# Start-up of the prepare phase: DMA queue assignment, order of the early transposes and row evacuations, and the engine split of the hH/hL rounding

A Trainium2 kernel in raw Bass, reviewed for correctness before it was run.

## The reference

~~~python
import jax, jax.numpy as jnp
from jax import lax
import numpy as np
D_MODEL = 1024
BATCH = 1
SEQ = 2048
DEPTH = 1
DEC_BATCH = 8
DEC_SEQ = 1
PAST_LEN = 4096
PAGE_SIZE = 128
HEAD_DIM = D_MODEL // 8
HEADS_PER_GROUP = 4
ATTN_PATTERNS = ((128, 1), (512, 4), (2048, 16))
N_ATTN_GROUPS = len(ATTN_PATTERNS)
QKV_WIDTH = N_ATTN_GROUPS * HEADS_PER_GROUP * HEAD_DIM
ATTN_WIDTH = HEADS_PER_GROUP * HEAD_DIM
POOL_WINDOWS = (2, 4, 8, 16)
N_POOL_GROUPS = len(POOL_WINDOWS)
POOL_GROUP_DIM = D_MODEL // 8
POOL_WIDTH = N_POOL_GROUPS * POOL_GROUP_DIM
POOL_STATE = max(POOL_WINDOWS) - 1
Q_BLOCK = 128
IN_WIDTH = 3 * QKV_WIDTH + ATTN_WIDTH + 2 * POOL_WIDTH + 2 * D_MODEL
EPS = 1e-6
kernel_name = 'dilated_attn_pool_gated_hybrid_step'
def rms_norm(x, gain):
    xf = x.astype(jnp.float32)
    return xf * lax.rsqrt(jnp.mean(xf * xf, axis=-1, keepdims=True) + EPS) * gain.astype(jnp.float32)
def mixer_inputs(x, c, norm_g, w_ada, b_ada, w_in, q_gain, k_gain):
    B, L, _ = x.shape
    shift, scale, gate = jnp.split(jax.nn.silu(c) @ w_ada + b_ada, 3, axis=-1)
    h = (rms_norm(x, norm_g) * (1.0 + scale[:, None].astype(jnp.float32))
         + shift[:, None].astype(jnp.float32)).astype(x.dtype)
    proj = h @ w_in
    sizes = (QKV_WIDTH, QKV_WIDTH, QKV_WIDTH, ATTN_WIDTH, POOL_WIDTH, POOL_WIDTH, D_MODEL, D_MODEL)
    cuts = [sum(sizes[:i + 1]) for i in range(len(sizes) - 1)]
    q, k, v, z_a, u_b, z_b, g_a, g_b = jnp.split(proj, cuts, axis=-1)
    heads = (B, L, N_ATTN_GROUPS, HEADS_PER_GROUP, HEAD_DIM)
    q = rms_norm(q.reshape(heads), q_gain[:, None, :]) * (HEAD_DIM ** -0.5)
    k = rms_norm(k.reshape(heads), k_gain[:, None, :])
    v = v.reshape(heads).astype(jnp.float32)
    return q, k, v, z_a, u_b, z_b, g_a, g_b, gate
def dilated_attn_prompt(q, k, v, window, dilation):
    B, L, H, E = q.shape
    n_back = window // dilation
    span = dilation * Q_BLOCK
    Lp = -(-L // span) * span
    M = Lp // dilation
    nb = M // Q_BLOCK
    def to_blocks(t):
        t = jnp.pad(t, ((0, 0), (0, Lp - L), (0, 0), (0, 0)))
        t = t.reshape(B, M, dilation, H, E).transpose(0, 2, 1, 3, 4)
        return t.reshape(B, dilation, nb, Q_BLOCK, H, E)
    def with_prev(t):
        prev = jnp.pad(t, ((0, 0), (0, 0), (1, 0), (0, 0), (0, 0), (0, 0)))[:, :, :nb]
        return jnp.concatenate([prev, t], axis=3)
    qb = to_blocks(q)
    kc = with_prev(to_blocks(k))
    vc = with_prev(to_blocks(v))
    s = jnp.einsum('brnqhe,brnkhe->brnhqk', qb, kc)
    i = jnp.arange(Q_BLOCK)[:, None]
    j = jnp.arange(2 * Q_BLOCK)[None, :]
    dist = Q_BLOCK + i - j
    blk = jnp.arange(nb)[:, None, None]
    valid = (dist >= 0) & (dist <= n_back) & ((blk > 0) | (j >= Q_BLOCK))
    s = jnp.where(valid[:, None], s, -jnp.inf)
    lse = jax.nn.logsumexp(s, axis=-1)
    p = jnp.exp(s - lse[..., None])
    o = jnp.einsum('brnhqk,brnkhe->brnqhe', p, vc)
    o = o.reshape(B, dilation, M, H, E).transpose(0, 2, 1, 3, 4).reshape(B, Lp, H, E)[:, :L]
    lse = lse.transpose(0, 1, 2, 4, 3).reshape(B, dilation, M, H).transpose(0, 2, 1, 3).reshape(B, Lp, H)[:, :L]
    return o, lse
def dilated_attn_sample(q, k_new, v_new, kv_buf, window, dilation):
    B, S, H, E = q.shape
    Lb = kv_buf.shape[1]
    n_back = window // dilation
    k_all = jnp.concatenate([kv_buf[:, :, 0].astype(jnp.float32), k_new], axis=1)
    v_all = jnp.concatenate([kv_buf[:, :, 1].astype(jnp.float32), v_new], axis=1)
    idx = Lb + jnp.arange(S)[:, None] - dilation * jnp.arange(n_back + 1)[None, :]
    valid = idx >= 0
    idx = jnp.maximum(idx, 0)
    kg = k_all[:, idx]
    vg = v_all[:, idx]
    s = jnp.einsum('bshe,bsjhe->bshj', q, kg)
    s = jnp.where(valid[:, None, :], s, -jnp.inf)
    lse = jax.nn.logsumexp(s, axis=-1)
    p = jnp.exp(s - lse[..., None])
    o = jnp.einsum('bshj,bsjhe->bshe', p, vg)
    keep = min(window, Lb + S)
    new_buf = jnp.stack([k_all, v_all], axis=2)[:, Lb + S - keep:].astype(kv_buf.dtype)
    return o, lse, new_buf
def combine_groups(outs, lses):
    o = jnp.stack(outs, axis=2)
    w = jax.nn.softmax(jnp.stack(lses, axis=2), axis=2)
    a = jnp.einsum('blgh,blghe->blhe', w, o)
    return a.reshape(a.shape[0], a.shape[1], ATTN_WIDTH)
def pool_mix(u_full, n_new, pos0, w_pool, b_pool, pool_scale):
    B, N, _ = u_full.shape
    u = u_full.astype(jnp.float32).reshape(B, N, N_POOL_GROUPS, POOL_GROUP_DIM)
    cs = jnp.cumsum(u, axis=1)
    pos = pos0 + jnp.arange(n_new)
    means = []
    for g, w in enumerate(POOL_WINDOWS):
        csg = cs[:, :, g]
        lag = jnp.pad(csg, ((0, 0), (w, 0), (0, 0)))[:, :N]
        wsum = (csg - lag)[:, N - n_new:]
        cnt = jnp.minimum(w, pos + 1).astype(jnp.float32)
        means.append(wsum / cnt[None, :, None])
    mixed = jnp.stack(means, axis=2) - u[:, N - n_new:]
    y = jnp.einsum('blgc,gcd->blgd', mixed, w_pool.astype(jnp.float32)) + b_pool.astype(jnp.float32)
    return y.reshape(B, n_new, POOL_WIDTH) * pool_scale.astype(jnp.float32)
def mixer_output(x, a, p, z_a, z_b, g_a, g_b, gate, w_a_out, w_b_out, w_out):
    ya = (a.astype(x.dtype) * jax.nn.silu(z_a)) @ w_a_out
    yb = (p.astype(x.dtype) * jax.nn.silu(z_b)) @ w_b_out
    m = jax.nn.sigmoid(g_a) * ya + jax.nn.sigmoid(g_b) * yb
    return x + gate[:, None] * (m @ w_out)
def layer_prompt(x, c, norm_g, w_ada, b_ada, w_in, q_gain, k_gain, w_pool, b_pool, pool_scale,
                 w_a_out, w_b_out, w_out):
    L = x.shape[1]
    q, k, v, z_a, u_b, z_b, g_a, g_b, gate = mixer_inputs(x, c, norm_g, w_ada, b_ada, w_in, q_gain, k_gain)
    outs, lses, kv_new = [], [], []
    for g, (window, dilation) in enumerate(ATTN_PATTERNS):
        o, lse = dilated_attn_prompt(q[:, :, g], k[:, :, g], v[:, :, g], window, dilation)
        outs.append(o)
        lses.append(lse)
        kv_new.append(jnp.stack([k[:, :, g], v[:, :, g]], axis=2)[:, L - min(window, L):].astype(x.dtype))
    a = combine_groups(outs, lses)
    p = pool_mix(u_b, L, 0, w_pool, b_pool, pool_scale)
    pool_new = u_b[:, max(L - POOL_STATE, 0):]
    y = mixer_output(x, a, p, z_a, z_b, g_a, g_b, gate, w_a_out, w_b_out, w_out)
    return y, kv_new[0], kv_new[1], kv_new[2], pool_new
def layer_sample(x, c, kv_w128, kv_w512, kv_w2048, pool_buf, norm_g, w_ada, b_ada, w_in, q_gain, k_gain,
                 w_pool, b_pool, pool_scale, w_a_out, w_b_out, w_out):
    S = x.shape[1]
    q, k, v, z_a, u_b, z_b, g_a, g_b, gate = mixer_inputs(x, c, norm_g, w_ada, b_ada, w_in, q_gain, k_gain)
    outs, lses, kv_new = [], [], []
    for g, ((window, dilation), buf) in enumerate(zip(ATTN_PATTERNS, (kv_w128, kv_w512, kv_w2048))):
        o, lse, nbuf = dilated_attn_sample(q[:, :, g], k[:, :, g], v[:, :, g], buf, window, dilation)
        outs.append(o)
        lses.append(lse)
        kv_new.append(nbuf)
    a = combine_groups(outs, lses)
    u_full = jnp.concatenate([pool_buf.astype(u_b.dtype), u_b], axis=1)
    p = pool_mix(u_full, S, PAST_LEN, w_pool, b_pool, pool_scale)
    pool_new = u_full[:, u_full.shape[1] - POOL_STATE:].astype(pool_buf.dtype)
    y = mixer_output(x, a, p, z_a, z_b, g_a, g_b, gate, w_a_out, w_b_out, w_out)
    return y, kv_new[0], kv_new[1], kv_new[2], pool_new
def setup_inputs(seed: int = 0) -> dict:
    key = jax.random.key(seed)
    ks = jax.random.split(key, 24)
    f32 = jnp.float32
    nrm = lambda k, shape, s: jax.random.normal(k, shape, f32) * s
    kv_shape = lambda w: (DEPTH, DEC_BATCH, min(w, PAST_LEN), 2, HEADS_PER_GROUP, HEAD_DIM)
    return {
        'x_prompt': nrm(ks[0], (BATCH, SEQ, D_MODEL), 1.0),
        'x_sample': nrm(ks[1], (DEC_BATCH, DEC_SEQ, D_MODEL), 1.0),
        'state_kv_w128': nrm(ks[2], kv_shape(ATTN_PATTERNS[0][0]), 1.0),
        'state_kv_w512': nrm(ks[3], kv_shape(ATTN_PATTERNS[1][0]), 1.0),
        'state_kv_w2048': nrm(ks[4], kv_shape(ATTN_PATTERNS[2][0]), 1.0),
        'state_pool': nrm(ks[5], (DEPTH, DEC_BATCH, POOL_STATE, POOL_WIDTH), 1.0),
        'c_prompt': nrm(ks[6], (BATCH, D_MODEL), 1.0),
        'c_sample': nrm(ks[7], (DEC_BATCH, D_MODEL), 1.0),
        'norm_g': 1.0 + nrm(ks[8], (DEPTH, D_MODEL), 0.02),
        'w_ada': nrm(ks[9], (DEPTH, D_MODEL, 3 * D_MODEL), D_MODEL ** -0.5),
        'b_ada': nrm(ks[10], (DEPTH, 3 * D_MODEL), 0.02),
        'w_in': nrm(ks[11], (DEPTH, D_MODEL, IN_WIDTH), D_MODEL ** -0.5),
        'q_gain': 1.0 + nrm(ks[12], (DEPTH, N_ATTN_GROUPS, HEAD_DIM), 0.02),
        'k_gain': 1.0 + nrm(ks[13], (DEPTH, N_ATTN_GROUPS, HEAD_DIM), 0.02),
        'w_pool': nrm(ks[14], (DEPTH, N_POOL_GROUPS, POOL_GROUP_DIM, POOL_GROUP_DIM), POOL_GROUP_DIM ** -0.5),
        'b_pool': nrm(ks[15], (DEPTH, N_POOL_GROUPS, POOL_GROUP_DIM), 0.02),
        'pool_scale': 1.0 + nrm(ks[16], (DEPTH, POOL_WIDTH), 0.02),
        'w_a_out': nrm(ks[17], (DEPTH, ATTN_WIDTH, D_MODEL), ATTN_WIDTH ** -0.5),
        'w_b_out': nrm(ks[18], (DEPTH, POOL_WIDTH, D_MODEL), POOL_WIDTH ** -0.5),
        'w_out': nrm(ks[19], (DEPTH, D_MODEL, D_MODEL), D_MODEL ** -0.5),
    }
def reference(x_prompt, x_sample, state_kv_w128, state_kv_w512, state_kv_w2048, state_pool,
              c_prompt, c_sample, norm_g, w_ada, b_ada, w_in, q_gain, k_gain, w_pool, b_pool,
              pool_scale, w_a_out, w_b_out, w_out):
    y_p, y_s = x_prompt, x_sample
    new_p = [[], [], [], []]
    new_s = [[], [], [], []]
    for l in range(DEPTH):
        y_p, *st_p = layer_prompt(y_p, c_prompt, norm_g[l], w_ada[l], b_ada[l], w_in[l], q_gain[l], k_gain[l],
                                  w_pool[l], b_pool[l], pool_scale[l], w_a_out[l], w_b_out[l], w_out[l])
        y_s, *st_s = layer_sample(y_s, c_sample, state_kv_w128[l], state_kv_w512[l], state_kv_w2048[l],
                                  state_pool[l], norm_g[l], w_ada[l], b_ada[l], w_in[l], q_gain[l], k_gain[l],
                                  w_pool[l], b_pool[l], pool_scale[l], w_a_out[l], w_b_out[l], w_out[l])
        for lst, s_ in zip(new_p, st_p):
            lst.append(s_)
        for lst, s_ in zip(new_s, st_s):
            lst.append(s_)
    kv128_p = jnp.stack(new_p[0])
    kv512_p = jnp.stack(new_p[1])
    kv2048_p = jnp.stack(new_p[2])
    pool_p = jnp.stack(new_p[3])
    kv128_s = jnp.stack(new_s[0])
    kv512_s = jnp.stack(new_s[1])
    kv2048_s = jnp.stack(new_s[2])
    pool_s = jnp.stack(new_s[3])
    return (y_p, y_s, kv128_p, kv512_p, kv2048_p, pool_p, kv128_s, kv512_s, kv2048_s, pool_s)
_drawn_inputs = setup_inputs
def setup_inputs(seed=0):
    import zlib
    import numpy as np
    out = dict(_drawn_inputs(seed))
    spreads = {}
    factors = {'norm_g': 3.421, 'q_gain': 8.0, 'k_gain': 4.5, 'b_pool': 8.0, 'pool_scale': 8.0}
    for name, (base, spread) in spreads.items():
        noise = np.random.default_rng([zlib.crc32(name.encode()), seed]).standard_normal(out[name].shape)
        drawn = base * np.exp(spread * noise) if base else spread * noise
        out[name] = __import__('jax').numpy.asarray(drawn.astype(out[name].dtype))
    for name, factor in factors.items():
        out[name] = (out[name] * factor).astype(out[name].dtype)
    return out
~~~

## The kernel before

This version passed the check below.

Parts that the change does not touch are left out, as marked.

~~~python
from contextlib import ExitStack
import concourse.bass as bass
from concourse import mybir
F32 = mybir.dt.float32
F32R = mybir.dt.float32r
ALU = mybir.AluOpType
ACT = mybir.ActivationFunctionType
AX = mybir.AxisListType
P = 128
D = 1024
KT = D // P
SEQ = 2048
NS = 8
TT = SEQ + NS
HEADS, GROUPS, E = 4, 3, 128
PATTERNS = ((128, 1), (512, 4), (2048, 16))
BLOCKS = SEQ // P
CH = 512
NCH = SEQ // CH
NBC = 5
BCH = -(-TT // NBC)
CQ, CK, CV, CZA, CU, CZB, CGA = 0, 1536, 3072, 4608, 5120, 5632, 6144
POOLS = (2, 4, 8, 16)
PADU = 16
NPS = 15
EPS = 1e-6
MASKED = -1e30
LEAD = 16
LEAD_DMA = 16
OW = E + 2
NO = GROUPS * HEADS
# ... lines 32 to 40 left out
def build(nc, x_prompt, x_sample, state_kv_w128, state_kv_w512, state_kv_w2048, state_pool, c_prompt, c_sample,
          norm_g, w_ada, b_ada, w_in, q_gain, k_gain, w_pool, b_pool, pool_scale, w_a_out, w_b_out, w_out,
          y_p, y_s, kv128_p, kv512_p, kv2048_p, pool_p, kv128_s, kv512_s, kv2048_s, pool_s):
    states = (state_kv_w128, state_kv_w512, state_kv_w2048)
    kv_p = (kv128_p, kv512_p, kv2048_p)
    kv_s = (kv128_s, kv512_s, kv2048_s)
    xp, yp = x_prompt[0], y_p[0]
    xs = x_sample.rearrange("b s d -> (b s) d")
    ys = y_s.rearrange("b s d -> (b s) d")
    w_in_v = w_in[0].rearrange("(k p) c -> p k c", p=P)
    o_dram = nc.dram_tensor("o_dram", [SEQ, NO, OW], F32, kind="Internal").ap()
    bT_dram = nc.dram_tensor("bT_dram", [4, P, TT], F32, kind="Internal").ap()
    gT_dram = nc.dram_tensor("gT_dram", [20, P, TT], F32, kind="Internal").ap()
    samp_dram = nc.dram_tensor("samp_dram", [NS, 3, NO, E], F32, kind="Internal").ap()
    gate_dram = nc.dram_tensor("gate_dram", [1 + NS, D], F32, kind="Internal").ap()
    snew_dram = nc.dram_tensor("snew_dram", [NS, HEADS, GROUPS], F32, kind="Internal").ap()
    pnew_dram = nc.dram_tensor("pnew_dram", [NS, HEADS, GROUPS], F32, kind="Internal").ap()
# ... lines 58 to 63 left out
    with whole:
        def scope(stack):
            def sb(name, shape, dt=F32, side=None):
                return stack.enter_context(nc.sbuf_tensor(name, shape, dt, side=side))
            def ps(name, shape, dt=F32):
                return stack.enter_context(nc.psum_tensor(name, shape, dt))
            def sem(name):
                one = nc.alloc_semaphore(name=name)
# ... lines 72 to 75 left out
        keep_sb, _, keep_sem = scope(whole)
        ident = keep_sb("ident", [P, P])
        vecT = keep_sb("vecT", [P, 40])
        aTs = keep_sb("aTs", [P, HEADS, NS])
        bulk = keep_sem("bulk")
        passed = {e.engine: keep_sem(f"passed{i}") for i, e in enumerate((nc.sync, nc.gpsimd, nc.vector))}
        late = keep_sem("late")
        big = ExitStack()
        whole.enter_context(big)
        big_sb, _, _ = scope(big)
        hH = big_sb("hH", [P, KT, TT], F32R)
        hL = big_sb("hL", [P, KT, TT], F32R)
        w_first = prepare(nc, scope, locals())
        end_phase()
        attend(nc, scope, locals())
        end_phase()
        ol, cw = branches(nc, scope, locals())
        end_phase()
        big.close()
        combine(nc, scope, locals())
def prepare(nc, scope, v):
    xp, xs, hH, hL, ident, vecT = v["xp"], v["xs"], v["hH"], v["hL"], v["ident"], v["vecT"]
    w_ada_v = v["w_ada"][0].rearrange("(k p) c -> p k c", p=P)
    gate_dram = v["gate_dram"]
    NC = 1 + NS
    XR, WR, SR = 8, 2, 3
    NX = SEQ // P
    NH = NCH * KT
    stack = ExitStack()
    with stack:
        sb, ps, sem = scope(stack)
        with ExitStack() as same_place:
            w_first = scope(same_place)[0]("w_first", [P, 3, KT, P])
        w_st0 = sb("w_st0", [P, KT, 512])
        rows = sb("rows", [40, P])
        c_in = sb("c_in", [NC, D])
        c_sig = sb("c_sig", [NC, D])
        scT = sb("scT", [P, KT, NC])
        b_gate = sb("b_gate", [NC, D])
        gate_sb = c_in
        rows_sb = c_sig
        w_st = [w_st0] + [sb(f"w_st{i}", [P, KT, 512]) for i in range(1, WR)]
        xt = [sb(f"xt{i}", [P, D]) for i in range(XR)]
        xst = sb("xst", [NS, D])
        junk = sb("junk", [P, D], mybir.dt.bfloat16)
        ss = sb("ss", [P, NX + 1])
        ms = sb("ms", [P, NX + 1])
        rs = sb("rs", [P, NX + 1])
        mhalf = sb("mhalf", [P, 1])
        addT = sb("addT", [P, KT, NC])
        scl1 = sb("scl1", [P, KT, NC])
        mulT = sb("mulT", [P, KT, NC])
        hst = [sb(f"hst{i}", [P, CH]) for i in range(SR)]
        hs_m = sb("hs_m", [P, KT, NS])
        hs_t = sb("hs_t", [P, KT, NS])
        ps_t = [ps(f"ps_t{i}", [P, CH]) for i in range(4)]
        ps_small = ps("ps_small", [P, 512])
        ps_mod = ps("ps_mod", [P, 512])
        ps_row = [ps(f"ps_row{i}", [P, 512]) for i in range(2)]
        mod = ps_mod[:, 0:2 * KT * NC].rearrange("p (f c) -> p f c", c=NC)
        cT = ps_small[:, 64:64 + KT * NC].rearrange("p (k c) -> p k c", c=NC)
        xsT = ps_small[:, 256:256 + KT * NS].rearrange("p (k c) -> p k c", c=NS)
        rows_in, c_landed, bg_landed, xs_landed = (sem(n) for n in ("rows_in", "c_landed", "bg_landed", "xs_landed"))
        w_landed = [sem(f"wa_landed{i}") for i in range(WR)]
        x_landed = [sem(f"x_landed{i}") for i in range(XR)]
        w_used, ident_zero, ident_ready, mhalf_ready = (sem(n) for n in ("wa_used", "ident_zero", "ident_ready", "mhalf_ready"))
        rows_T, vec_ready, c_sigm, c_silu, c_T, sc_ready = (sem(n) for n in ("rows_T", "vec_ready", "c_sigm", "c_silu", "c_T", "sc_ready"))
        mod_step, mod_ready, row_evac, mod_T, gate_ready = (sem(n) for n in ("mod_step", "mod_ready", "row_evac", "mod_T", "gate_ready"))
        squared, x_normed, xs_normed = (sem(n) for n in ("squared", "x_normed", "xs_normed"))
        mean_ready = [sem(n) for n in ("mean_ready", "mean_s_ready")]
        powered = [sem(n) for n in ("powered", "powered_s")]
        hT_done, h_mod, h_lo = (sem(n) for n in ("hT_done", "h_mod", "h_lo"))
        h_hi = {who: sem(f"h_hi_{who}") for who in ("act", "pool", "dve")}
        samp_T, samp_step, samp_hi, gate_stored, first_in = (sem(n) for n in ("samp_T", "samp_step", "samp_hi", "gate_stored", "first_in"))
        def squares_before(t):
            return t if t < 3 else t + 1
        HI = ("act", "pool", "dve", "act")
        def hi_count(who, n):
            return sum(HI[m % len(HI)] == who for m in range(n + 1))
        with nc.Block() as block:
            @block.sync
            def _(sp):
                sp.dma_start(rows[0:24, :], v["b_ada"][0].rearrange("(a b) -> a b", b=P)).then_inc(rows_in, 16)
                sp.dma_start(rows[24:32, :], v["norm_g"][0].rearrange("(a b) -> a b", b=P)).then_inc(rows_in, 16)
                sp.dma_start(rows[32:36, :], v["b_pool"][0]).then_inc(rows_in, 16)
                sp.dma_start(rows[36:40, :], v["pool_scale"][0].rearrange("(a b) -> a b", b=P)).then_inc(rows_in, 16)
                sp.dma_start(c_in[0:1, :], v["c_prompt"]).then_inc(c_landed, 16)
                sp.dma_start(c_in[1:NC, :], v["c_sample"]).then_inc(c_landed, 16)
                sp.dma_start(b_gate[:, :], v["b_ada"][0:1, 2 * D:3 * D].to_broadcast([NC, D])).then_inc(bg_landed, 16)
                sp.dma_start(xst[:, :], xs).then_inc(xs_landed, 16)
                def load_w(n):
                    if n >= WR:
                        sp.wait_ge(w_used, n - WR + 1)
                    sp.dma_start(w_st[n % WR][:, :, :], w_ada_v[:, :, n * 512:(n + 1) * 512]).then_inc(w_landed[n % WR], 16)
                def load_x(t):
                    if t >= XR:
                        sp.wait_ge(hT_done, ((t - XR) // 4 + 1) * KT)
                    sp.dma_start(xt[t % XR][:, :], xp[t * P:(t + 1) * P, :]).then_inc(x_landed[t % XR], 16)
                load_w(0)
                load_w(1)
                for t in range(3):
                    load_x(t)
                load_w(2)
                load_x(3)
                load_x(4)
                load_w(3)
                for t in range(5, XR):
                    load_x(t)
                load_w(4)
                load_w(5)
                for t in range(XR, NX):
                    load_x(t)
                sp.wait_ge(w_used, 5)
                for i, c0 in enumerate((CQ, CK, CV)):
                    sp.dma_start(w_first[:, i, :, :], v["w_in_v"][:, :, c0:c0 + P]).then_inc(first_in, 16)
                sp.wait_ge(first_in, 48)
                sp.wait_ge(gate_ready, 2)
                sp.dma_start(gate_dram, gate_sb[:, :]).then_inc(gate_stored, 16)
                sp.wait_ge(gate_stored, 16)
            @block.gpsimd
            def _(pool):
                nc.gpsimd.memset(ident[:, :], 0.0).then_inc(ident_zero, 1)
                nc.gpsimd.memset(mhalf[:, :], -0.5).then_inc(mhalf_ready, 1)
                pool.wait_ge(ident_zero, 1)
                nc.gpsimd.affine_select(out=ident[:, :], in_=ident[:, :], compare_op=ALU.not_equal, fill=1.0,
                                        base=0, pattern=[[-1, P]], channel_multiplier=1).then_inc(ident_ready, 1)
                pool.wait_ge(mhalf_ready, 1)
                def power(t):
                    rows_n = P if t < NX else NS
                    pool.wait_ge(mean_ready[t == NX], t + 1 if t < NX else 1)
                    nc.gpsimd.tensor_tensor(rs[0:rows_n, t:t + 1], ms[0:rows_n, t:t + 1], mhalf[0:rows_n, :],
                                            ALU.pow).then_inc(powered[t == NX], 1)
                for t in (*range(XR), NX):
                    power(t)
                for tc in range(NCH):
                    for k in range(KT):
                        n = tc * KT + k
                        if 0 < tc < NCH - 1 and k % 2 == 0:
                            power(4 * (tc + 1) + k // 2)
                        if HI[n % 4] == "pool":
                            pool.wait_ge(h_mod, n + 1)
                            nc.gpsimd.tensor_copy(hH[:, k, tc * CH:(tc + 1) * CH], hst[n % SR][:, :]).then_inc(h_hi["pool"], 1)
                    if tc == 0:
                        pool.wait_ge(samp_step, 2)
                        nc.gpsimd.tensor_copy(hH[:, :, SEQ:TT], hs_t[:, :, :]).then_inc(samp_hi, 1)
            @block.scalar
            def _(act):
                act.wait_ge(c_landed, 32)
                nc.scalar.activation(c_sig[:, :], c_in[:, :], ACT.Sigmoid).then_inc(c_sigm, 1)
                def square(t):
                    act.wait_ge(x_landed[t % XR], 16 * (t // XR) + 16)
                    if t:
                        act.wait_ge(squared, squares_before(t))
                    nc.scalar.activation(junk[:, :], xt[t % XR][:, :], ACT.Square, accum_out=ss[:, t:t + 1]).then_inc(squared, 1)
                for t in range(3):
                    square(t)
                act.wait_ge(xs_landed, 16)
                act.wait_ge(squared, 3)
                nc.scalar.activation(junk[0:NS, :], xst[:, :], ACT.Square, accum_out=ss[0:NS, NX:NX + 1]).then_inc(squared, 1)
                for t in range(3, XR):
                    square(t)
                act.wait_ge(mod_ready, 2)
                for tc in range(NCH):
                    for k in range(KT):
                        n = tc * KT + k
                        if 0 < tc < NCH - 1 and k % 2 == 0:
                            square(4 * (tc + 1) + k // 2)
                        act.wait_ge(hT_done, n + 1)
                        if n >= SR:
                            act.wait_ge(h_lo, n - SR + 1)
                        nc.scalar.activation(hst[n % SR][:, :], ps_t[n % 4][:, :], ACT.Identity, bias=addT[:, k, 0:1],
                                             scale=mulT[:, k, 0:1]).then_inc(h_mod, 1)
                        if HI[n % 4] == "act":
                            act.wait_ge(h_mod, n + 1)
                            nc.scalar.activation(hH[:, k, tc * CH:(tc + 1) * CH], hst[n % SR][:, :], ACT.Copy).then_inc(h_hi["act"], 1)
            @block.vector
            def _(dve):
                dve.wait_ge(rows_T, 1)
                nc.vector.tensor_copy(vecT[:, :], ps_small[:, 0:40]).then_inc(vec_ready, 1)
                dve.wait_ge(c_sigm, 1)
                nc.vector.tensor_tensor(c_sig[:, :], c_sig[:, :], c_in[:, :], ALU.mult).then_inc(c_silu, 1)
                dve.wait_ge(c_T, 1)
                nc.vector.tensor_copy(scT[:, :, :], cT).then_inc(sc_ready, 1)
                def normalise(t):
                    samp = t == NX
                    tile, rows_n = (xst, NS) if samp else (xt[t % XR], P)
                    dve.wait_ge(squared, 4 if samp else squares_before(t) + 1)
                    nc.vector.tensor_scalar(ms[0:rows_n, t:t + 1], ss[0:rows_n, t:t + 1], 1.0 / D, EPS,
                                            ALU.mult, ALU.add).then_inc(mean_ready[samp], 1)
                    dve.wait_ge(powered[samp], 1 if samp else t + 1)
                    nc.vector.tensor_scalar(tile[:, :], tile[:, :], rs[0:rows_n, t:t + 1], None,
                                            ALU.mult).then_inc(xs_normed if samp else x_normed, 1)
                def row_out(n):
                    dve.wait_ge(w_used, n + 1)
                    if n >= 2:
                        dve.wait_ge(mod_T, n - 1)
                    nc.vector.tensor_copy(rows_sb[:, (n % 2) * 512:(n % 2 + 1) * 512], ps_row[n % 2][0:NC, :]).then_inc(row_evac, 1)
                def gate_out(j):
                    dve.wait_ge(w_used, 5 + j)
                    cols = slice(j * 512, (j + 1) * 512)
                    nc.vector.tensor_tensor(gate_sb[:, cols], ps_row[j][0:NC, :], b_gate[:, cols], ALU.add).then_inc(gate_ready, 1)
                normalise(0)
                row_out(0)
                normalise(1)
                normalise(2)
                row_out(1)
                normalise(3)
                row_out(2)
                for t in range(4, XR - 1):
                    normalise(t)
                row_out(3)
                dve.wait_ge(mod_T, 4)
                dve.wait_ge(vec_ready, 1)
                nc.vector.tensor_tensor(addT[:, :, :], mod[:, 0:KT, :], vecT[:, 0:KT].unsqueeze(2).to_broadcast([P, KT, NC]),
                                        ALU.add).then_inc(mod_ready, 1)
                nc.vector.tensor_tensor(scl1[:, :, :], mod[:, KT:2 * KT, :],
                                        vecT[:, KT:2 * KT].unsqueeze(2).to_broadcast([P, KT, NC]), ALU.add).then_inc(mod_step, 1)
                dve.wait_ge(mod_step, 1)
                nc.vector.tensor_scalar(scl1[:, :, :], scl1[:, :, :], 1.0, None, ALU.add).then_inc(mod_step, 1)
                dve.wait_ge(mod_step, 2)
                nc.vector.tensor_tensor(mulT[:, :, :], scl1[:, :, :], vecT[:, 24:32].unsqueeze(2).to_broadcast([P, KT, NC]),
                                        ALU.mult).then_inc(mod_ready, 1)
                normalise(XR - 1)
                normalise(NX)
                dve.wait_ge(bg_landed, 16)
                for tc in range(NCH):
                    for k in range(KT):
                        n = tc * KT + k
                        cols = slice(tc * CH, (tc + 1) * CH)
                        if 0 < tc < NCH - 1 and k % 2 == 0:
                            normalise(4 * (tc + 1) + k // 2)
                        if HI[n % 4] == "dve":
                            dve.wait_ge(h_mod, n + 1)
                            nc.vector.tensor_copy(hH[:, k, cols], hst[n % SR][:, :]).then_inc(h_hi["dve"], 1)
                        dve.wait_ge(h_hi[HI[n % 4]], hi_count(HI[n % 4], n))
                        nc.vector.tensor_tensor(hL[:, k, cols], hst[n % SR][:, :], hH[:, k, cols].bitcast(F32),
                                                ALU.subtract).then_inc(h_lo, 1)
                    if tc == 0:
                        dve.wait_ge(mod_ready, 2)
                        dve.wait_ge(samp_T, 1)
                        nc.vector.tensor_tensor(hs_m[:, :, :], xsT, mulT[:, :, 1:NC], ALU.mult).then_inc(samp_step, 1)
                        dve.wait_ge(samp_step, 1)
                        nc.vector.tensor_tensor(hs_t[:, :, :], hs_m[:, :, :], addT[:, :, 1:NC], ALU.add).then_inc(samp_step, 1)
                    elif tc < NCH - 1:
                        gate_out(tc - 1)
                dve.wait_ge(samp_hi, 1)
                nc.vector.tensor_tensor(hL[:, :, SEQ:TT], hs_t[:, :, :], hH[:, :, SEQ:TT].bitcast(F32), ALU.subtract)
            @block.tensor
            def _(pe):
                pe.wait_ge(ident_ready, 1)
                pe.wait_ge(rows_in, 64)
                nc.tensor.transpose(ps_small[:, 0:40], rows[:, :], ident[0:40, 0:40]).then_inc(rows_T, 1)
                pe.wait_ge(c_silu, 1)
                for k in range(KT):
                    last = nc.tensor.transpose(cT[:, k, :], c_sig[:, k * P:(k + 1) * P], ident[0:NC, 0:NC])
                last.then_inc(c_T, 1)
                pe.wait_ge(sc_ready, 1)
                def row(n):
                    pe.wait_ge(w_landed[n % WR], 16 * (n // WR) + 16)
                    if n >= 2:
                        pe.wait_ge(row_evac, n - 1)
                    for k in range(KT):
                        last = nc.tensor.matmul(ps_row[n % 2][0:NC, :], scT[:, k, :], w_st[n % WR][:, k, :],
                                                start=(k == 0), stop=(k == KT - 1))
                    last.then_inc(w_used, 1)
                def row_T(n):
                    pe.wait_ge(row_evac, n + 1)
                    for f in range(4):
                        last = nc.tensor.transpose(mod[:, 4 * n + f, :], rows_sb[:, (n % 2) * 512 + f * P:(n % 2) * 512 + (f + 1) * P],
                                                   ident[0:NC, 0:NC])
                    last.then_inc(mod_T, 1)
                row(0)
# ... lines 348 to 353 left out
                row_T(3)
                for tc in range(NCH):
                    pe.wait_ge(x_normed, 4 * tc + 4)
                    for k in range(KT):
                        n = tc * KT + k
                        if n >= 4:
                            pe.wait_ge(h_mod, n - 3)
                        for i in range(4):
                            last = nc.tensor.transpose(ps_t[n % 4][:, i * P:(i + 1) * P],
                                                       xt[(4 * tc + i) % XR][:, k * P:(k + 1) * P], ident[:, :])
                        last.then_inc(hT_done, 1)
                    if tc == 0:
                        pe.wait_ge(xs_normed, 1)
                        for k in range(KT):
                            last = nc.tensor.transpose(xsT[:, k, :], xst[:, k * P:(k + 1) * P], ident[0:NS, 0:NS])
                        last.then_inc(samp_T, 1)
                    elif tc < NCH - 1:
                        row(3 + tc)
    return w_first
def branches(nc, scope, v):
    hH, hL, ident, vecT, aTs = (v[n] for n in ("hH", "hL", "ident", "vecT", "aTs"))
    w_in_v, bT_dram, gT_dram, bulk, late = (v[n] for n in ("w_in_v", "bT_dram", "gT_dram", "bulk", "late"))
    o_dram, samp_dram, snew_dram, pnew_dram, states = (v[n] for n in ("o_dram", "samp_dram", "snew_dram", "pnew_dram", "states"))
    pool_p, pool_s, state_pool = v["pool_p"][0, 0], v["pool_s"][0], v["state_pool"][0]
    PAIRS, NF = 4, 28
    SCORE0, SOFT0, VALUE0, END0 = 12, 20, 22, 26
    BH = NS * HEADS
    HE = HEADS * E
    stack = ExitStack()
    with stack:
# ... lines 384 to 400 left out
        with pooling:
            pool_sb, _, _ = scope(pooling)
            uT = pool_sb("uT", [P, PADU + TT], side="right")
            run = [pool_sb(f"run{i}", [P, PADU + SEQ], side="right") for i in range(2)]
            mixed = pool_sb("mixed", [P, TT], side="right")
            zS = pool_sb("zS", [P, TT], side="right")
        ol, cw = combine_tiles(sb)
        kt = [sb(f"kt{g}", [P, HE]) for g in range(GROUPS)]
# ... lines 409 to 442 left out
        def cols_of(c):
            return slice(c * BCH, min((c + 1) * BCH, TT))
        def width(c):
            return cols_of(c).stop - cols_of(c).start
# ... lines 447 to 452 left out
        def carried(g, b, which):
            W, d = PATTERNS[g]
            rows = states[g][0, bass.ds(b, 1), :, which, :, :].rearrange("o w h e -> (o w) (h e)")
            return strided(rows, 0, P, d)
        with nc.Block() as block:
            @block.sync
            def _(sp):
# ... lines 460 to 468 left out
                def keys(b):
                    for g in range(GROUPS):
# ... lines 471 to 473 left out
                        sp.dma_start(qb[g][:, :], samp_dram[bass.ds(b, 1), 0, g * HEADS:(g + 1) * HEADS, :].rearrange("o h e -> o (h e)")
                                     .to_broadcast([P, HE])).then_inc(q_landed[g], 16)
                def values(b, i):
                    for g in range(GROUPS):
# ... lines 478 to 495 left out
                for i in range(2):
                    sp.dma_start(ol[i][:, :, :], o_dram[i * P:(i + 1) * P, :, :]).then_inc(ol_landed, 16)
                rows = lambda ap: ap.rearrange("b n e -> b (n e)")
                sp.dma_start(rows(q_new[:, :, :]), rows(samp_dram[:, 0])).then_inc(qk_in, 16)
                sp.dma_start(rows(kv_new[:, :, :]), rows(samp_dram[:, 1])).then_inc(qk_in, 16)
                sp.wait_ge(snew_ready, 1)
                sp.dma_start(rows(kv_new[:, :, :]), rows(samp_dram[:, 2])).then_inc(vnew_in, 16)
                sp.dma_start(snew_dram.rearrange("b h g -> b (h g)"), snew[:, :, :].rearrange("b h g -> b (h g)")).then_inc(snew_out, 16)
                sp.wait_ge(snew_out, 16)
# ... lines 505 to 516 left out
                sp.wait_ge(out_stored[NBC - 1], LEAD_DMA + 16 * 4)
                sp.dma_start(zs[:, :, :], gT_dram[0:4, :, SEQ:TT].rearrange("f p t -> p f t")).then_inc(zs_in, 16)
                sp.wait_ge(p_ready, 2)
                sp.dma_start(pnew_dram.rearrange("b h g -> (b h) g"), pcn[:, :]).then_inc(pn_out, 16)
# ... lines 521 to 531 left out
                for i in range(2):
                    sp.wait_ge(b_stored[i], 16 * PAIRS * NBC // 2)
            @block.gpsimd
            def _(pool):
                nc.gpsimd.memset(uT[:, 0:PADU], 0.0).then_inc(pad_ready, 1)
                for t in range(PADU):
                    nc.gpsimd.memset(recip[:, t:t + 1], 1.0 / (t + 1)).then_inc(pad_ready, 1)
                def split_hi(n, slot, landed):
                    pool.wait_ge(w_landed[slot], landed)
                    pool.wait_ge(proj_done, after((n - 1) * NBC - 1))
                    apart(pool, v["passed"])
                    nc.gpsimd.tensor_copy(wH[slot][:, :, :], wst[slot][:, :, :]).then_inc(w_hi, 1)
                pool.wait_ge(w_hi, 1)
                split_hi(1, 1, 16)
# ... lines 546 to 549 left out
            def _(dve):
# ... lines 551 to 562 left out
                def windows(p):
# ... lines 564 to 568 left out
                    for s in range(p + 1):
                        shift = 1 << s
                        first += shift
                        dst = run[s % 2]
                        chained(nc.vector.tensor_tensor(dst[:, first:], src[:, first:PADU + SEQ], src[:, first - shift:PADU + SEQ - shift], ALU.add))
                        src = dst
                    nc.vector.scalar_tensor_tensor(mixed[:, w:SEQ], src[:, PADU + w:], 1.0 / w, uT[:, PADU + w:PADU + SEQ], ALU.mult, ALU.subtract)
                    chained(nc.vector.tensor_tensor(src[:, PADU:PADU + w], src[:, PADU:PADU + w], recip[:, 0:w], ALU.mult))
                    nc.vector.tensor_tensor(mixed[:, 0:w], src[:, PADU:PADU + w], uT[:, PADU:PADU + w], ALU.subtract)
                    nc.vector.tensor_copy(utail[:, p, :], uT[:, PADU + SEQ - NPS:]).then_inc(tail_saved, 1)
                    u_s = uT[:, PADU + SEQ:]
                    rows = spT[:, p, :].rearrange("p (b j) -> p b j", j=NPS)[:, :, NPS - (w - 1):]
# ... lines 581 to 646 left out
                nc.vector.tensor_tensor(diag[:, :, :], pn[:, :].unsqueeze(2).to_broadcast([NS, NO, NS]),
                                        ident[0:NS, 0:NS].unsqueeze(1).to_broadcast([NS, NO, NS]), ALU.mult).then_inc(diag_ready, 1)
                dve.wait_ge(pT_done, 1)
                nc.vector.tensor_copy(pT[:, :, :].rearrange("p g n -> p (g n)"), ppool[1][:, 0:GROUPS * BH]).then_inc(pT_ready, 1)
# ... lines 651 to 811 left out
def shifted_copy(eng, v, g, b, done, piece=0, pieces=1):
    W = PATTERNS[g][0]
# ... lines 814 to 821 left out
def attend(nc, scope, v):
    hH, hL, ident = v["hH"], v["hL"], v["ident"]
    w_in_v, o_dram, samp_dram, bulk = v["w_in_v"], v["o_dram"], v["samp_dram"], v["bulk"]
    SAMP = BLOCKS
    PAIR = 2
    UNITS = PAIR * GROUPS
    STEPS = UNITS * (BLOCKS + 1)
    NB = UNITS * BLOCKS
    ROUNDS = HEADS // PAIR
    plan = [(u, b, u * BLOCKS + b if b < BLOCKS else u) for u in range(UNITS) for b in range(BLOCKS + 1)]
    PIECES = 8
    PACE = STEPS // (NS // ROUNDS * PIECES)
    RKV, RQ, RT, RS, RO = 8, 2, 4, 2, 6
# ... lines 835 to 847 left out
    with stack:
# ... lines 849 to 895 left out
        with nc.Block() as block:
            @block.sync
            def _(sp):
                def load(r, u):
# ... lines 900 to 902 left out
                    for i, c0 in enumerate((CQ, CK, CV)):
                        sp.dma_start(wst[:, i, :, :], w_in_v[:, :, bass.ds(h * E + (c0 + g * HEADS * E), E)]).then_inc(w_landed, 16)
                sp.dma_start(gains[:, 0, :, :].rearrange("p g e -> p (g e)"), v["q_gain"].rearrange("o g e -> o (g e)").to_broadcast([P, GROUPS * E])).then_inc(gain_in, 16)
                sp.dma_start(gains[:, 1, :, :].rearrange("p g e -> p (g e)"), v["k_gain"].rearrange("o g e -> o (g e)").to_broadcast([P, GROUPS * E])).then_inc(gain_in, 16)
                sp.sem_inc(w_landed, 48)
                def body(r):
# ... lines 909 to 923 left out
            def _(pool):
                pool.sem_inc(w_hi, LEAD)
                pool.sem_inc(powered, LEAD)
                nc.gpsimd.memset(mask[:, :], 0.0).then_inc(mask_step, 1)
                nc.gpsimd.memset(mhalf[:, :], -0.5).then_inc(mhalf_ready, 1)
                pool.wait_ge(mask_step, 1)
                nc.gpsimd.affine_select(out=mask[:, 0:P], in_=mask[:, 0:P], compare_op=ALU.is_ge, fill=-MASKED,
# ... lines 931 to 934 left out
                def split_hi(u, slot, k):
# ... lines 936 to 938 left out
                    apart(pool, v["passed"])
                    nc.gpsimd.tensor_copy(three(wH[slot][:, k, :]), wst[:, :, k, :]).then_inc(w_hi, 1)
                def power(r, s):
                    n = r * STEPS + s
                    rows = P if plan[s][1] < BLOCKS else NS
                    pool.wait_ge(meaned, after(n))
                    nc.gpsimd.tensor_tensor(rs[0:rows, s % 2, :], ms[0:rows, s % 2, :], mhalf[0:rows, :], ALU.pow).then_inc(powered, 1)
                def body(r):
                    for s in range(STEPS):
# ... lines 948 to 953 left out
            def _(act):
# ... lines 955 to 962 left out
                def project_read(r, s):
# ... lines 964 to 970 left out
                    for i in range(2):
                        act.wait_ge(squared, after(2 * n + i - 1))
                        nc.scalar.activation(junk[0:rows, :], src[0:rows, i * P:(i + 1) * P], ACT.Square,
                                             accum_out=ss[0:rows, s % 2, i:i + 1]).then_inc(squared, 1)
                    if b < BLOCKS:
                        jj = r * NB + j
# ... lines 977 to 1052 left out
            def _(dve):
# ... lines 1054 to 1061 left out
                def mean(r, s):
# ... lines 1063 to 1067 left out
                    dve.wait_ge(powered, after(n - 1))
                    nc.vector.tensor_scalar(ms[0:rows, s % 2, :], ss[0:rows, s % 2, :], 1.0 / E, EPS, ALU.mult, ALU.add).then_inc(meaned, 1)
                def normalise(r, s):
                    u, b, j = plan[s]
# ... lines 1072 to 1131 left out
            def _(pe):
# ... lines 1133 to 1145 left out
                def transposes(r, s):
# ... lines 1147 to 1153 left out
                    nc.tensor.transpose(pqk[:, 0:P], qn[:, j % RQ, :], ident[:, :])
                    nc.tensor.transpose(pqk[:, P:2 * P], kv[:, j % RKV, 0, :], ident[:, :]).then_inc(t_done, 1)
                def scores(r, s):
                    u, b, j = plan[s]
# ... lines 1158 to 1164 left out
                    if prev:
                        nc.tensor.matmul(psc[j % 2][:, 0:P], qkT[:, j % RT, 0, :], qkT[:, (j - 1) % RT, 1, :], start=True, stop=True)
                    nc.tensor.matmul(psc[j % 2][:, P:2 * P], qkT[:, j % RT, 0, :], qkT[:, j % RT, 1, :], start=True, stop=True).then_inc(s_done, 1)
                def probs_T(r, s):
                    u, b, j = plan[s]
# ... lines 1170 to 1175 left out
                    if block_tokens(g, b)[2]:
                        nc.tensor.transpose(ppt[:, 0:P], pr[:, j % RS, 0:P], ident[:, :])
                    nc.tensor.transpose(ppt[:, P:2 * P], pr[:, j % RS, P:2 * P], ident[:, :]).then_inc(pt_done, 1)
                def values(r, s):
                    u, b, j = plan[s]
# ... lines 1181 to 1187 left out
                    if prev:
                        nc.tensor.matmul(po[j % 2][:, 0:E], prT[:, j % RS, 0:P], kv[:, (j - 1) % RKV, 1, :], start=True, stop=False)
                    nc.tensor.matmul(po[j % 2][:, 0:E], prT[:, j % RS, P:2 * P], kv[:, j % RKV, 1, :], start=not prev, stop=True).then_inc(pv_done, 1)
                def body(r):
                    for s in range(STEPS + 4):
# ... lines 1193 to 1203 left out
def combine(nc, scope, v):
# ... lines 1205 to 1208 left out
    NT, CW = 2, 2 * P
    CS = CW + NS
    NC = SEQ // CW
    RG, RA = 4, 4
    stack = ExitStack()
    with stack:
        sb, ps, sem = scope(stack)
        NW = 16
# ... lines 1217 to 1246 left out
        QC = D // 4
        pieces = [(slice(k, k + 4), slice(j * QC, (j + 1) * QC)) for j in range(4) for k in (0, 4)]
        pieces += [(slice(k, k + 2), slice(0, D)) for k in range(KT, NW, 2)]
        HI_AT = {1: (4,), 2: (5,), 3: (6, 7, 8), 4: (9,), 6: (10,), 7: (11,)}
        LO_AT = {1: (4,), 2: (5,), 3: (6, 7), 7: (10,), 8: (11,)}
        GROUPS_AT = ({KT - 1: 0}, {3: 0, KT - 1: 1}, {})
        POOLED = (8, 9)
# ... lines 1254 to 1264 left out
        with nc.Block() as block:
            @block.sync
            def _(sp):
# ... lines 1268 to 1303 left out
                gates(0, range(6, KT))
                sp.dma_start(gate_b[:, :], gate_dram[0:1, :].to_broadcast([P, D])).then_inc(gate_in, 16)
                def body(c, last, first=False):
                    for i in range(NT):
# ... lines 1308 to 1316 left out
                chunks(sp, body, lambda: body(0, False, True))
                sp.wait_ge(aT_gated, after(NC * NT - 1))
                sp.dma_start(ol[0][0:NS, :, :].rearrange("p n e -> p (n e)")[:, 0:D], xs).then_inc(samp_in, 16)
                sp.dma_start(ol[1][0:NS, :, :].rearrange("p n e -> p (n e)")[:, 0:D], gate_dram[1:1 + NS, :]).then_inc(samp_in, 16)
                sp.wait_ge(s_step, 4)
# ... lines 1322 to 1326 left out
            def _(pool):
                def split(c):
                    pool.wait_ge(pa_done, after(c * KT - 1))
                    pool.wait_ge(bl_in, c * 16 + 16)
                    apart(pool, v["passed"])
                    nc.gpsimd.tensor_copy(abH[:, 4:8, :], bl[:, :, :]).then_inc(ab_hi, 1)
                split(0)
                for i, n in enumerate(POOLED):
# ... lines 1335 to 1343 left out
            def _(act):
# ... lines 1345 to 1381 left out
                for i in range(NT):
                    act.wait_ge(y_out[i], LEAD_DMA + 16 * NC)
            @block.vector
            def _(dve):
# ... lines 1386 to 1546 left out
_INS = ["x_prompt", "x_sample", "state_kv_w128", "state_kv_w512", "state_kv_w2048", "state_pool", "c_prompt", "c_sample", "norm_g",
        "w_ada", "b_ada", "w_in", "q_gain", "k_gain", "w_pool", "b_pool", "pool_scale", "w_a_out", "w_b_out", "w_out"]
_OUTS = [(1, SEQ, D), (NS, 1, D), (1, 1, 128, 2, HEADS, E), (1, 1, 512, 2, HEADS, E), (1, 1, 2048, 2, HEADS, E), (1, 1, NPS, 512),
         (1, NS, 128, 2, HEADS, E), (1, NS, 512, 2, HEADS, E), (1, NS, 2048, 2, HEADS, E), (1, NS, NPS, 512)]
def kernel(**inputs):
# ... lines 1552 to 1557 left out
    for name in _INS:
        a = _np.ascontiguousarray(inputs[name])
        arrays[f"in_{name}_dram"] = a
        args.append(nc.dram_tensor(f"in_{name}_dram", a.shape, _mybir.dt.from_np(a.dtype), kind="ExternalInput").ap())
    for i, shape in enumerate(_OUTS):
        args.append(nc.dram_tensor(f"out_{i}_dram", shape, F32, kind="ExternalOutput").ap())
# ... lines 1564 to 1567 left out
~~~

## The change

Small loads (`rows`, `b_gate`, `xst`) move to the scalar queue, so the sync queue starts with `c_in`, `w_st` and `xt`. The `c` chain (sigmoid, silu, transpose, `scT`) now runs ahead of the `rows` transpose, which is only needed later for `vecT`. Rounding into `hH` is done three times in four by VectorE and once by ScalarE, with a fourth `hst` buffer to let ScalarE run further ahead.

~~~diff
--- before.py
+++ after.py
@@ -97,9 +97,9 @@
     xp, xs, hH, hL, ident, vecT = v["xp"], v["xs"], v["hH"], v["hL"], v["ident"], v["vecT"]
     w_ada_v = v["w_ada"][0].rearrange("(k p) c -> p k c", p=P)
     gate_dram = v["gate_dram"]
     NC = 1 + NS
-    XR, WR, SR = 8, 2, 3
+    XR, WR, SR = 8, 2, 4
     NX = SEQ // P
     NH = NCH * KT
     stack = ExitStack()
     with stack:
@@ -144,26 +144,20 @@
         squared, x_normed, xs_normed = (sem(n) for n in ("squared", "x_normed", "xs_normed"))
         mean_ready = [sem(n) for n in ("mean_ready", "mean_s_ready")]
         powered = [sem(n) for n in ("powered", "powered_s")]
         hT_done, h_mod, h_lo = (sem(n) for n in ("hT_done", "h_mod", "h_lo"))
-        h_hi = {who: sem(f"h_hi_{who}") for who in ("act", "pool", "dve")}
+        h_hi = {who: sem(f"h_hi_{who}") for who in ("act", "dve")}
         samp_T, samp_step, samp_hi, gate_stored, first_in = (sem(n) for n in ("samp_T", "samp_step", "samp_hi", "gate_stored", "first_in"))
         def squares_before(t):
             return t if t < 3 else t + 1
-        HI = ("act", "pool", "dve", "act")
+        HI = ("dve", "dve", "dve", "act")
         def hi_count(who, n):
             return sum(HI[m % len(HI)] == who for m in range(n + 1))
         with nc.Block() as block:
             @block.sync
             def _(sp):
-                sp.dma_start(rows[0:24, :], v["b_ada"][0].rearrange("(a b) -> a b", b=P)).then_inc(rows_in, 16)
-                sp.dma_start(rows[24:32, :], v["norm_g"][0].rearrange("(a b) -> a b", b=P)).then_inc(rows_in, 16)
-                sp.dma_start(rows[32:36, :], v["b_pool"][0]).then_inc(rows_in, 16)
-                sp.dma_start(rows[36:40, :], v["pool_scale"][0].rearrange("(a b) -> a b", b=P)).then_inc(rows_in, 16)
                 sp.dma_start(c_in[0:1, :], v["c_prompt"]).then_inc(c_landed, 16)
                 sp.dma_start(c_in[1:NC, :], v["c_sample"]).then_inc(c_landed, 16)
-                sp.dma_start(b_gate[:, :], v["b_ada"][0:1, 2 * D:3 * D].to_broadcast([NC, D])).then_inc(bg_landed, 16)
-                sp.dma_start(xst[:, :], xs).then_inc(xs_landed, 16)
                 def load_w(n):
                     if n >= WR:
                         sp.wait_ge(w_used, n - WR + 1)
                     sp.dma_start(w_st[n % WR][:, :, :], w_ada_v[:, :, n * 512:(n + 1) * 512]).then_inc(w_landed[n % WR], 16)
@@ -172,15 +166,15 @@
                         sp.wait_ge(hT_done, ((t - XR) // 4 + 1) * KT)
                     sp.dma_start(xt[t % XR][:, :], xp[t * P:(t + 1) * P, :]).then_inc(x_landed[t % XR], 16)
                 load_w(0)
                 load_w(1)
-                for t in range(3):
-                    load_x(t)
+                load_x(0)
+                load_x(1)
                 load_w(2)
+                load_x(2)
                 load_x(3)
-                load_x(4)
                 load_w(3)
-                for t in range(5, XR):
+                for t in range(4, XR):
                     load_x(t)
                 load_w(4)
                 load_w(5)
                 for t in range(XR, NX):
@@ -206,21 +200,20 @@
                     nc.gpsimd.tensor_tensor(rs[0:rows_n, t:t + 1], ms[0:rows_n, t:t + 1], mhalf[0:rows_n, :],
                                             ALU.pow).then_inc(powered[t == NX], 1)
                 for t in (*range(XR), NX):
                     power(t)
-                for tc in range(NCH):
-                    for k in range(KT):
-                        n = tc * KT + k
-                        if 0 < tc < NCH - 1 and k % 2 == 0:
-                            power(4 * (tc + 1) + k // 2)
-                        if HI[n % 4] == "pool":
-                            pool.wait_ge(h_mod, n + 1)
-                            nc.gpsimd.tensor_copy(hH[:, k, tc * CH:(tc + 1) * CH], hst[n % SR][:, :]).then_inc(h_hi["pool"], 1)
-                    if tc == 0:
-                        pool.wait_ge(samp_step, 2)
-                        nc.gpsimd.tensor_copy(hH[:, :, SEQ:TT], hs_t[:, :, :]).then_inc(samp_hi, 1)
+                pool.wait_ge(samp_step, 2)
+                nc.gpsimd.tensor_copy(hH[:, :, SEQ:TT], hs_t[:, :, :]).then_inc(samp_hi, 1)
+                for t in range(XR, NX):
+                    power(t)
             @block.scalar
             def _(act):
+                act.dma_start(rows[0:24, :], v["b_ada"][0].rearrange("(a b) -> a b", b=P)).then_inc(rows_in, 16)
+                act.dma_start(rows[24:32, :], v["norm_g"][0].rearrange("(a b) -> a b", b=P)).then_inc(rows_in, 16)
+                act.dma_start(rows[32:36, :], v["b_pool"][0]).then_inc(rows_in, 16)
+                act.dma_start(rows[36:40, :], v["pool_scale"][0].rearrange("(a b) -> a b", b=P)).then_inc(rows_in, 16)
+                act.dma_start(b_gate[:, :], v["b_ada"][0:1, 2 * D:3 * D].to_broadcast([NC, D])).then_inc(bg_landed, 16)
+                act.dma_start(xst[:, :], xs).then_inc(xs_landed, 16)
                 act.wait_ge(c_landed, 32)
                 nc.scalar.activation(c_sig[:, :], c_in[:, :], ACT.Sigmoid).then_inc(c_sigm, 1)
                 def square(t):
                     act.wait_ge(x_landed[t % XR], 16 * (t // XR) + 16)
@@ -249,14 +242,14 @@
                             act.wait_ge(h_mod, n + 1)
                             nc.scalar.activation(hH[:, k, tc * CH:(tc + 1) * CH], hst[n % SR][:, :], ACT.Copy).then_inc(h_hi["act"], 1)
             @block.vector
             def _(dve):
-                dve.wait_ge(rows_T, 1)
-                nc.vector.tensor_copy(vecT[:, :], ps_small[:, 0:40]).then_inc(vec_ready, 1)
                 dve.wait_ge(c_sigm, 1)
                 nc.vector.tensor_tensor(c_sig[:, :], c_sig[:, :], c_in[:, :], ALU.mult).then_inc(c_silu, 1)
                 dve.wait_ge(c_T, 1)
                 nc.vector.tensor_copy(scT[:, :, :], cT).then_inc(sc_ready, 1)
+                dve.wait_ge(rows_T, 1)
+                nc.vector.tensor_copy(vecT[:, :], ps_small[:, 0:40]).then_inc(vec_ready, 1)
                 def normalise(t):
                     samp = t == NX
                     tile, rows_n = (xst, NS) if samp else (xt[t % XR], P)
                     dve.wait_ge(squared, 4 if samp else squares_before(t) + 1)
@@ -273,13 +266,13 @@
                 def gate_out(j):
                     dve.wait_ge(w_used, 5 + j)
                     cols = slice(j * 512, (j + 1) * 512)
                     nc.vector.tensor_tensor(gate_sb[:, cols], ps_row[j][0:NC, :], b_gate[:, cols], ALU.add).then_inc(gate_ready, 1)
+                row_out(0)
                 normalise(0)
-                row_out(0)
                 normalise(1)
+                row_out(1)
                 normalise(2)
-                row_out(1)
                 normalise(3)
                 row_out(2)
                 for t in range(4, XR - 1):
                     normalise(t)
@@ -322,14 +315,14 @@
                 nc.vector.tensor_tensor(hL[:, :, SEQ:TT], hs_t[:, :, :], hH[:, :, SEQ:TT].bitcast(F32), ALU.subtract)
             @block.tensor
             def _(pe):
                 pe.wait_ge(ident_ready, 1)
-                pe.wait_ge(rows_in, 64)
-                nc.tensor.transpose(ps_small[:, 0:40], rows[:, :], ident[0:40, 0:40]).then_inc(rows_T, 1)
                 pe.wait_ge(c_silu, 1)
                 for k in range(KT):
                     last = nc.tensor.transpose(cT[:, k, :], c_sig[:, k * P:(k + 1) * P], ident[0:NC, 0:NC])
                 last.then_inc(c_T, 1)
+                pe.wait_ge(rows_in, 64)
+                nc.tensor.transpose(ps_small[:, 0:40], rows[:, :], ident[0:40, 0:40]).then_inc(rows_T, 1)
                 pe.wait_ge(sc_ready, 1)
                 def row(n):
                     pe.wait_ge(w_landed[n % WR], 16 * (n // WR) + 16)
                     if n >= 2:
~~~

## The check

The check is the build for the chip, then a run in the instruction-level simulator with its race detector on. The run must end, and the outputs must be finite and agree with the reference within bounds. The ways it can end:

A. it passes
B. a data race: two accesses to the same memory (SBUF, PSUM or DRAM) that nothing orders, a PSUM bank conflict among them
C. a semaphore race: a wait that different increments can meet, or an increment or clear that is not ordered with a wait and can change what the wait sees
D. deadlock or hang: instructions wait on each other for ever, whether the build finds the cycle, the simulator stops, or the run times out
E. NaN or inf turns up in an output or on the way
F. wrong values: finite, but they differ from the reference by more than the check allows
G. a read of memory that was never written or still holds another tile's data, or an access out of bounds
H. the build refuses the kernel: no space, an operand or instruction that the hardware rules do not allow, or a check of the builder such as low-precision accumulation
I. the chip stops the program with an error

## The review, before the run

**PSUM bank `ps_small` (least trust).** This one 2 KiB bank holds three things: the `rows` transpose in columns 0:40, `cT` in 64:136 and `xsT` in 256:320.

Before the change, PE wrote columns 0:40 first and DVE copied `vecT`. Only then did DVE produce `c_silu`, on which PE waited before writing `cT`. DVE's program order therefore kept PE out of the bank while DVE read it.

After the change, PE runs `last.then_inc(c_T, 1)`, then `pe.wait_ge(rows_in, 64)`, then `nc.tensor.transpose(ps_small[:, 0:40], ...)`. Only after that does it run `pe.wait_ge(sc_ready, 1)`. DVE wakes on `c_T` and runs `nc.vector.tensor_copy(scT[:, :, :], cT)`, which reads the same bank on all 128 partitions.

Nothing orders that read against the `rows` transpose. `rows_in` comes from DMAs, and `sc_ready` is waited on one instruction too late. The four small `rows` loads should land long before DMA, sigmoid, multiply and eight transposes have finished. PE would then write right behind `c_T`, just when DVE starts reading.

The bytes are disjoint, so values would survive a byte-level view. The Trainium skill's "PSUM — Partial Sum Buffer" page counts a PE write against a VectorE read in the same bank and quadrant as a collision even at disjoint columns. Moving `pe.wait_ge(sc_ready, 1)` above the `rows` transpose would close it.

**Other PSUM.**
- The later `vecT` read waits on `rows_T`. PE's next writes go to `ps_row`, which is another bank.
- `xsT` is written long after both early reads.
- `ps_row` alternates and is guarded by `row_evac`.
- `ps_mod` is read only after `mod_T` reaches 4.
- `ps_t` has four banks, guarded by `pe.wait_ge(h_mod, n - 3)`.

**`hst` ring with SR = 4.** ScalarE waits for `h_lo >= n - 3` before it writes slot n % 4, so the subtract of n - 4 is complete. That subtract follows the `hH` copy of n - 4 through `h_hi`, whichever engine made the copy. Safe.

**`h_hi` counts.** `hi_count("dve", n)` counts DVE's own copies up to n, and the "act" count covers n % 4 == 3. Each producer increments once per copy, and no "pool" lookup remains. Safe.

**Pool order.** Powers 0..7 and NX come first, then `samp_step >= 2`, then powers 8..15. DVE issues both `samp_step` increments at the end of tc = 0, before `normalise(8)`. Means 8..15 arrive in order in tc 1 and 2. No cycle.

**Start-up cycles.**
- `row_out(0)` needs only `row(0)`, hence `load_w(0)`.
- `row_out(1)` now follows `normalise(0)` and `normalise(1)`, whose loads precede `load_w(2)`.
- `normalise(2)` and `normalise(3)` need x2 and x3, which sit behind `load_w(2)` and its wait `w_used >= 1`.
- `load_w(3)` needs `w_used >= 2`, which does not depend on x.
- x4..x7 precede `load_w(4)`. No deadlock found.

**DMA semaphores.** `rows_in` takes 4 × 16 = 64, `c_landed` 32, and `bg_landed` and `xs_landed` 16 each. Every wait is for the full total. Moving the issuing queue changes none of them.

**Aliases.** `rows_sb` is `c_sig`. `row_out(0)` waits for `w_used`, which PE raises after the `cT` transposes have read `c_sig`. `gate_sb` is written late. `w_first` overlaps `w_st0` and waits for `w_used >= 5`. Safe.

**Space.** `hH` and `hL` take 131,584 bytes per partition. The `prepare` tiles take about 94.5 KiB-thousand bytes (94,544) with the fourth `hst`, and the kept tiles 800. That is about 226,930 of 229,376. The previous version already used about 224,880, above the usual figure net of DMA scratch, so the build must use a smaller reserve. About 2.4 KB remains before that reserve is taken off, a small risk.

**Numerics.** The same rounding to F32R and the same subtraction are used, on another engine. No change expected.

Chances: A 0.22, B 0.66, C 0.02, D 0.02, E 0.01, F 0.01, G 0.01, H 0.04, I 0.01.

Forecast: B

## The result

The version failed with a data race.

~~~text
PsumBankConflict: PSUM bank conflict (core 0): PE WRITE(ps_small) and the earlier DVE READ(ps_small) both use PSUM bank 4, partitions 0-31, and nothing orders them: the earlier instruction is DVE instruction #2 and engine PE is only synchronized with DVE instructions through #1. Two engines may not access one 2048-byte PSUM bank within the same 32-partition quadrant at the same time, reads included and whether or not their bytes overlap (here partitions 0-127 on DVE and 0-127 on PE): the bank is one single-ported RAM per partition and the hardware does not arbitrate. On trn2 the NEFF runs to completion and NRT reports TRAINIUM_NC_ERROR_TYPE_PSUM_COLLISION (NRT_EXEC_COMPLETED_WITH_ERR, code 1004), a colliding read can return corrupted data and a colliding Activation or DVE write is mostly dropped; measured for every pairing of a PE write, an Activation read or write and a DVE read or write in one block, clean across quadrants and across banks. Order the two with a semaphore wait, or put them on different banks. (neuron-cc's scheduler fences such pairs, in a pass concourse does not run; Tile serializes the accesses to each PSUM bank.)
Prior Instruction I-315 : DVE TensorCopy wait:S[c_T]>=1 out=[dt.float32@scT_set:[[72, 128], [1, 72]]] in=[dt.float32@ps_small_set+64:[[512, 128], [1, 72]]]  update:S[sc_ready]++1
Current Instruction I-541 :  PE Matmult wait:S[rows_in]>=64 out=[dt.float32@ps_small_set:[[512, 128], [1, 40]]] in=[dt.float32@ident_set:[[128, 40], [1, 40]], dt.float32@rows_set:[[128, 40], [1, 128]]] start_tensor_calc=True stop_tensor_calc=True is_transpose=True tile_size=(64, 128) tile_position=(0, 0)  update:S[rows_T]++1
~~~

## The repair

A later version passed the same check. Against the failing version:

~~~diff
--- before.py
+++ after.py
@@ -314,21 +314,21 @@
                 dve.wait_ge(samp_hi, 1)
                 nc.vector.tensor_tensor(hL[:, :, SEQ:TT], hs_t[:, :, :], hH[:, :, SEQ:TT].bitcast(F32), ALU.subtract)
             @block.tensor
             def _(pe):
                 pe.wait_ge(ident_ready, 1)
                 pe.wait_ge(c_silu, 1)
                 for k in range(KT):
                     last = nc.tensor.transpose(cT[:, k, :], c_sig[:, k * P:(k + 1) * P], ident[0:NC, 0:NC])
                 last.then_inc(c_T, 1)
+                pe.wait_ge(sc_ready, 1)
                 pe.wait_ge(rows_in, 64)
                 nc.tensor.transpose(ps_small[:, 0:40], rows[:, :], ident[0:40, 0:40]).then_inc(rows_T, 1)
-                pe.wait_ge(sc_ready, 1)
                 def row(n):
                     pe.wait_ge(w_landed[n % WR], 16 * (n // WR) + 16)
                     if n >= 2:
                         pe.wait_ge(row_evac, n - 1)
                     for k in range(KT):
                         last = nc.tensor.matmul(ps_row[n % 2][0:NC, :], scT[:, k, :], w_st[n % WR][:, k, :],
                                                 start=(k == 0), stop=(k == KT - 1))
                     last.then_inc(w_used, 1)
                 def row_T(n):
~~~

## Why

**The fault.** `ps_small` is one PSUM bank with three users: the `rows` transpose in columns 0:40, `cT` in 64:136 and `xsT` in 256:320. The columns are disjoint, but the check orders engines by bank and 32-partition quadrant, whatever the bytes.

The failing PE program runs in this order:

1. `pe.wait_ge(c_silu, 1)`
2. eight transposes into `cT`, the last with `last.then_inc(c_T, 1)`
3. `pe.wait_ge(rows_in, 64)`
4. `nc.tensor.transpose(ps_small[:, 0:40], rows[:, :], ident[0:40, 0:40]).then_inc(rows_T, 1)`
5. `pe.wait_ge(sc_ready, 1)`

The DVE program multiplies `c_sig` by `c_in` (instruction 1, which raises `c_silu`). It then waits for `c_T` and runs `nc.vector.tensor_copy(scT[:, :, :], cT).then_inc(sc_ready, 1)` (instruction 2).

Step 2 releases the DVE read. Step 4 writes the same bank, and the only wait between them is on `rows_in`, which counts four DMAs of 16 and says nothing about DVE. The wait that covers the read is step 5, one instruction too late.

So at step 4 the newest DVE instruction PE knows of is the one behind `c_silu`. This is the message's "engine PE is only synchronized with DVE instructions through #1", against "DVE instruction #2". The bank number agrees: four `ps_t` tiles come first, so `ps_small` is bank 4. The printed offsets agree as well: the copy reads from `ps_small_set+64`, 72 elements, and the transpose writes 40 elements from offset 0.

**Why the version before passed.** PE transposed `rows` first and then waited for `c_silu`. DVE copied `vecT` before it raised `c_silu`, so that wait covered the read of columns 0:40 before PE wrote `cT`. After `cT` came `pe.wait_ge(sc_ready, 1)`, with no further write to the bank before it. The swap kept the data dependences of each product but put a second write to the bank ahead of the wait for the first product's read.

**The repair.** It moves `pe.wait_ge(sc_ready, 1)` in front of `pe.wait_ge(rows_in, 64)` and the `rows` transpose. `sc_ready` is raised once, by the very copy that was unordered, so PE now knows of DVE instruction 2 before it writes. The two accesses can no longer overlap, so this is a cure and does not merely silence the check. Moving the wait past `pe.wait_ge(rows_in, 64)` has no effect of its own; only its place before the transpose matters.

The moved wait relies on the new DVE order, in which the `scT` copy stands before `dve.wait_ge(rows_T, 1)`. With the old DVE order, DVE would wait for `rows_T` before it raised `c_silu`, while PE would stop at `pe.wait_ge(c_silu, 1)`, ahead of the transpose that raises `rows_T`, and neither could go on, with or without the moved wait (not run).

The last PE writes to the bank, into `xsT`, come after `pe.wait_ge(x_normed, 4 * tc + 4)`. DVE raises `x_normed` in `normalise`, after the `vecT` copy in its program, so that read is covered too.

**What has nothing to do with it.** The repair leaves alone the loads moved to the scalar queue, `SR` of 4, the new `HI` split, the GpSimd order and the order of the `row_out` and `normalise` calls. The repaired version passed with all of them.

**Not settled.** The message reports missing order, not a measured overlap. No run shows how the arrival of the `rows` loads compares with the end of the `cT` transposes. A separate bank for the `rows` transpose is another cure the message allows, but `prepare` already uses all eight banks (four `ps_t`, `ps_small`, `ps_mod`, two `ps_row`).

## On a chip

Yes, whenever the two accesses overlap in time: the Trainium skill's page "PSUM — Partial Sum Buffer" reports that a TensorE write and a VectorE read on one bank and quadrant raise `PSUM_COLLISION` (status 1004) even at disjoint columns, and that a colliding read mostly returns wrong data. Here the wrong data would enter `scT`, which feeds the shift, scale and gate rows. How often the two would overlap is not shown.

## The review in hindsight

The forecast was right, and the review named the bank, both instructions and the later repair. The deciding step was to list all users of `ps_small` by bank, not by column, and then to ask what each PE wait implies about DVE: "`rows_in` comes from DMAs, and `sc_ready` is waited on one instruction too late."

Two lines were weaker. "`xsT` is written long after both early reads" closes a bank question by elapsed time; a line that closes it is `pe.wait_ge(x_normed, 4 * tc + 4)`, since DVE raises `x_normed` only after both copies. The statement that the `rows` loads "should land long before" the transposes finish is an estimate, which the verdict did not need because no order existed either way.

## What to carry to other kernels

When instructions on one engine are reordered, list every tile that shares a PSUM bank and recheck each access against each other engine's accesses to that bank, reads against reads included, even where the columns are disjoint. A wait that stood before the next write to the bank may now stand after it. For each such access, name the wait or explicit drain that covers the other engine's last access; a wait on a DMA semaphore says nothing about a compute engine's read unless the DMA itself was issued behind a wait or an explicit drain that covers that read.
